# A change to a kernel

A Trainium2 kernel in raw Bass. Each change is traced through the code before it is run; then its result is given, and at the end why.

## The inputs

From the reference program:

~~~python
D_MODEL = 1024
BATCH = 1
SEQ = 512
DEPTH = 1
GRID_W = 64
CTX_LEN = 256
N_MIXERS = 4
D_FF = 4 * D_MODEL
N_MOD = 6
EPS = 1e-6
CONV_W = 3
HG_HEAD_DIM = 128
HG_HEADS = D_MODEL // HG_HEAD_DIM
HG_CHUNK = 32
S5_GROUP = 16
S5_GROUPS = D_MODEL // S5_GROUP
S5_STATE = 64
S5_DT_MIN = 1e-3
S5_DT_MAX = 1e-1
NA_HEADS = 16
NA_HEAD_DIM = D_MODEL // NA_HEADS
NA_ROWS = 8
NA_COLS = 16
NA_STRIP = 2 * NA_COLS
DEPTH_2 = 2
N_ATTN_HEADS = 8
HEAD_DIM = D_MODEL // 16
ATTN_DIM = N_ATTN_HEADS * HEAD_DIM
Q_BLOCK = 128
FORGET_BIAS_MEAN = 3.0
POOL_WINDOWS = (2, 4, 8, 16)
N_POOL_GROUPS = len(POOL_WINDOWS)
POOL_GROUP_DIM = D_MODEL // 8
POOL_DIM = N_POOL_GROUPS * POOL_GROUP_DIM
EVEN_IN_DIM = 3 * ATTN_DIM + N_ATTN_HEADS + POOL_DIM
EVEN_MIX_DIM = ATTN_DIM + POOL_DIM
CONV_DIM = D_MODEL
CONV_WIDTH = 31
D_FF_2 = 2816
FFN_CONV_WIDTH = 3
N_EVEN = (DEPTH_2 + 1) // 2
N_ODD = DEPTH_2 // 2
_drawn_inputs = setup_inputs
def setup_inputs(seed=0):
    out = dict(first_inputs(seed))
    for name, value in second_inputs(seed + 1).items():
        if name != "x":
            out[name + "_2"] = value
    return out
def setup_inputs(seed=0):
    import zlib
    import numpy as np
    out = dict(_drawn_inputs(seed))
    spreads = {}
    factors = {'norm_gains': 3.136,
     'even_q_norm_g_2': 6.268,
     'even_k_norm_g_2': 4.957,
     'odd_dw_b_2': 3.386,
     'odd_ln_b_2': 6.951,
     'ffn_conv_b_2': 3.341,
     'odd_norm_g_2': 3.405,
     'odd_ln_g_2': 3.218}
    for name, (base, spread) in spreads.items():
        noise = np.random.default_rng([zlib.crc32(name.encode()), seed]).standard_normal(out[name].shape)
        drawn = base * np.exp(spread * noise) if base else spread * noise
        out[name] = jnp.asarray(drawn.astype(out[name].dtype))
    for name, factor in factors.items():
        out[name] = (out[name] * factor).astype(out[name].dtype)
    return out
~~~

## The kernel

This version passes the check below. Parts that the changes do not touch are left out, as marked.

~~~python
from contextlib import ExitStack
import concourse.bass as bass
from concourse import mybir
F32 = mybir.dt.float32
F32R = mybir.dt.float32r
ALU = mybir.AluOpType
ACT = mybir.ActivationFunctionType
AX = mybir.AxisListType
ds = bass.ds
P = 128
T = 512
TB = T // P
D = 1024
DC = D // P
F1 = 4 * D
F2 = 2816
NG = F2 // P
HEADS, DH = 8, 64
WINDOWS = (2, 4, 8, 16)
WINDOW_STEPS = sum(w.bit_length() - 1 + w - 1 for w in WINDOWS)
TAPS = 31
PADU = TAPS - 1
TAPS_PE = (0, 3, 4, 4, 4, 5, 9, 13)
TAPS_ADD = (10, 10, 10, 10, 10, 10, 9, 7)
TAPS_EARLY = 10
TAPS_DVE = tuple(TAPS - a - b for a, b in zip(TAPS_PE, TAPS_ADD))
RING = 6
POOL_SUMS = 4
EPS = 1e-6
UW = 256
MASKED = 1e30
LN_EXP, SILU, SIGMOID = "natural_log_exp_and_others", "silu_and_others", "sigmoid_and_others"
U_SCIN, U_SCOUT, U_MLP = 0, 12, 16
U_EVEN = U_MLP + 32
U_EOUT = U_EVEN + 8
U_PW1 = U_EOUT + 4 + 34
U_PW2 = U_PW1 + 8
U_FFN = (U_EOUT + 4, U_PW2 + 4)
U_END = U_FFN[1] + 34
GROUPS = ((0, 4, 8), (4, 4, 8), (8, 3, 6))
ROWS, TILE_ROWS = {}, []
# ... lines 42 to 52 left out
VT = len(TILE_ROWS)
TILE_COL = [sum(TILE_ROWS[:t]) for t in range(VT)]
S_EPS, S_BF, S_CS, S_MOD, S_DUMP = 0, 1, 2, 10, 58
S_MN, S_RS, S_RR = 112, 120, 128
S_GS0, S_MG0, S_GS1, S_MG1, S_Q8, S_RT = 66, 74, 82, 90, 98, 100
ST_X0, ST_Y0, ST_X1, ST_Y1, ST_X2, ST_F0, ST_X3, ST_F1 = range(8)
def summed(a):
    return (a // 2 + 1, (a + 1) // 2) if a < 8 else (a - 3, 4)
def window_mods(u):
    first = 8 + u + (u + 2) // 3
    return range(first, first + (2 if u % 3 == 0 else 1))
def scaled_tap(n, k):
    return sum(TAPS_ADD[:n]) + k
def added_tap(n, k):
    return scaled_tap(n, k) - n - 1
SUMMED_BY_PE = (ST_X1, ST_X2)
def summed_before(stat):
    return stat - sum(other < stat for other in SUMMED_BY_PE)
ROOT_LATE = (ST_X2, ST_F0, ST_F1)
def program(nc, i, out):
    ctx = ExitStack()
    with ctx:
        base = (nc.sbuf_base + 63) // 64 * 64
        def at(name, kib, shape, dt=F32):
            return nc.alloc_sbuf_tensor_at(name, shape, dt, offset=base + int(kib * 1024))
        def sem(name):
            return ctx.enter_context(nc.semaphore(name))
        X = at("X", 0, [P, DC, T])
        XH = at("XH", 16, [P, DC, T], F32R)
        XL = at("XL", 32, [P, DC, T], F32R)
        OT = at("OT", 16, [P, TB, T])
        PS = at("PS", 24, [P, 4, T])
        HH = at("HH", 48, [P, 8, T], F32R)
        HL = at("HL", 64, [P, 8, T], F32R)
        VROW = at("VROW", 48, [P, VT, P])
        CR = at("CR", 48, [97, HEADS, T])
        UP = at("UP", 64, [P, 4, 16 + T])
        PA = at("PA", 72.5, [P, 2, 16 + T])
        RAW = at("RAW", 80, [P, 2, 8, UW])
        WH = at("WH", 96, [P, 2, 8, UW], F32R)
        WL = at("WL", 112, [P, 2, 8, UW], F32R)
        Y = at("Y", 128, [P, DC, T])
        XROW = at("XROW", 128, [P, TB, D])
        QK = at("QK", 128, [P, 8, T])
        UPAD = at("UPAD", 128, [P, DC, PADU + T])
        VCOL = at("VCOL", 145, [P, sum(TILE_ROWS)])
        MACC = at("MACC", 148.5, [P, 6 * D])
        SQT = at("SQT", 148.5, [P, 8, T])
        V = at("V", 164.5, [P, TB, T])
        CV = at("CV", 148.5, [P, DC, T])
        ARAW = at("ARAW", 172.5, [P, 2, 8, UW])
        FRAW = at("FRAW", 172.5, [P, 8, P])
        FH = at("FH", 176.5, [P, 8, P], F32R)
        FL = at("FL", 180.5, [P, 8, P], F32R)
        DG = at("DG", 172.5, [P, 2, max(TAPS_PE), P])
        PIVOT = at("PIVOT", 186.5, [P, T])
        CP = at("CP", 48, [P, 8, T])
        PRD = at("PRD", 64, [P, RING, T])
        SQS = at("SQS", 76, [P, T])
        WP = at("WP", 184.5, [P, 4, P])
        QS = at("QS", 172.5, [97, 2, T])
        KS = at("KS", 176.5, [97, 2, T])
        PR = at("PR", 180.5, [P, 2, T])
        PT = at("PT", 188.5, [P, 2, T])
        TA = at("TA", 188.5, [P, 2, T])
        TF = at("TF", 192.5, [P, 2, T])
        CA = at("CA", 188.5, [8, 2, 256 + T])
        ZP = at("ZP", 196.5, [P, 2, 2 + T])
        R = at("R", 200.75, [P, T])
        SQ = at("SQ", 202.75, [P, T])
        IDENT = at("IDENT", 204.75, [P, P])
        ONES = at("ONES", 205.25, [P, P])
        BD = at("BD", 205.75, [P, P])
        MASK = at("MASK", 206.25, [P, P])
        small = at("small", 206.75, [P, 136])
        PS_ = ctx.enter_context(nc.psum_tensor("PSUM", [P, 8, T], F32))
        ST_BANK, COL_BANK = 4, 5
        S_BANKS = (2, 3, 6, 7)
        TURN_BANKS, LAST_BANKS = (6, 7, 4, 5), (2, 3, 6, 7)
        TAP_BANKS, SUM_BANK, SQUARE_BANK = ((4, 5), (6, 7)), 4, 5
        def col(name, k=0, n=1):
            t, r = ROWS[name]
            return VCOL[:, ds(k + (TILE_COL[t] + r), n)] if not isinstance(k, int) else \
                VCOL[:, TILE_COL[t] + r + k:TILE_COL[t] + r + k + n]
        def sc_(k, n=1):
            return small[:, k:k + n]
        s_raw = [sem("unit_loaded_even"), sem("unit_loaded_odd")]
# ... lines 140 to 144 left out
        s_vin0, s_vin, s_vin2 = sem("first_vectors_loaded"), sem("vectors_loaded"), sem("bf_loaded")
        s_const, s_const0 = sem("constants_ready"), sem("constants_cleared")
        s_xt, s_xe, s_vt, s_ve = sem("x_turned"), sem("x_copied"), sem("vectors_turned"), sem("vectors_copied")
        s_cs, s_sm = sem("silu_c"), sem("small_vector_step")
        s_ar = [sem("mod_weights_even"), sem("mod_weights_odd")]
# ... lines 150 to 168 left out
        a_t, a_tc, a_o, a_oe = (sem("attn_" + x) for x in ("turned", "copied", "out", "out_copied"))
        a_ot, a_h = sem("attn_out_turned"), sem("attn_out_hi")
        g_s, g_u, g_v, g_o, g_d, g_m = (sem("conf_" + x) for x in
                                        ("sigmoid", "input", "tap", "scaled_sum_added", "diagonals", "taps_pe"))
        g_p, g_a, g_x, g_z, g_n, g_c, g_k = (sem("conf_" + x) for x in
                                             ("scaled_taps", "scaled_taps_added", "chunk", "first_chunks_centred",
                                              "first_mean", "first_mean_copied", "minus_mean_weights"))
# ... lines 176 to 183 left out
        def wview(name, layer=0):
            return i[name][layer].rearrange("(k p) n -> p k n", p=P)
        @block.sync
        def _(sp):
            def load(u, j, w, c0, k0=0, kn=8):
                if not (isinstance(u, int) and u < 2):
                    sp.wait_ge(s_lo, u * 2 - 2)
                sp.dma_start(RAW[:, j, 0:kn, :], w[:, k0:k0 + kn, ds(c0, UW)]).then_inc(s_raw[j], 16)
            def load_mod(a):
                if a in (3, 5, 7, 9):
                    sp.wait_ge(s_ap, summed(a - 2)[1])
                elif a >= 2:
                    sp.wait_ge(s_ad, summed(a - 2)[0])
                sp.dma_start(ARAW[:, a % 2], ada[:, :, a * UW:a * UW + UW]).then_inc(s_ar[a % 2], 16)
            ada = wview("ada_w")
            x_rows = i["x"][0].rearrange("(b p) d -> p b d", p=P)
            def rows(name, ap, n):
                t, r = ROWS[name]
                sp.dma_start(VROW[r:r + n, t, :], ap).then_inc(s_vin if t else s_vin0, 16)
            def r128(ap):
                return ap.rearrange("(r p) -> r p", p=P)
# ... lines 205 to 209 left out
            load_mod(1)
            sp.dma_start(XROW[:, :, :], x_rows).then_inc(s_xin, 16)
            rows("even_norm", r128(i["even_norm_g_2"][0]), 8)
            rows("odd_norm", r128(i["odd_norm_g_2"][0]), 8)
# ... lines 214 to 273 left out
            def feed_forward(layer):
                up, down = wview("ffn_w_up_2", layer), wview("ffn_w_down_2", layer)
                u = U_FFN[layer]
                for first, steps, kn in GROUPS:
                    with sp.Fori(0, steps) as it:
                        load(it * 2 + u, 0, up, it * UW + first * UW)
                        load(it * 2 + (u + 1), 1, up, it * UW + (F2 + first * UW))
                    u += 2 * steps
                    with sp.Fori(0, 2) as it:
                        for j in range(2):
                            load(it * 2 + (u + j), j, down, it * (2 * UW) + j * UW, 2 * first, kn)
                    u += 4
# ... lines 286 to 295 left out
            feed_forward(1)
            rows_out = out[0].rearrange("(b p) d -> p b d", p=P)
            for n in range(3):
                sp.wait_ge(s_yc, 2 * n + 4)
                sp.dma_start(rows_out[:, :, n * UW:n * UW + UW], XROW[:, :, n * UW:n * UW + UW]).then_inc(s_out, 16)
            for b in range(TB):
                sp.wait_ge(s_ya, b + 1)
                sp.dma_start(out[0, b * P:b * P + P, 3 * UW:D], XROW[:, b, 3 * UW:D]).then_inc(s_out, 16)
            sp.wait_ge(s_out, 16 * (3 + TB))
        @block.gpsimd
        def _(pool):
            for m, v in ((IDENT, 0.0), (ONES, 1.0), (BD, 0.0), (MASK, 0.0)):
                pool.memset(m[:, :], v).then_inc(s_const0, 1)
            pool.memset(sc_(S_EPS), EPS).then_inc(s_const, 1)
            pool.wait_ge(s_const0, 4)
            pool.affine_select(out=IDENT[:, :], in_=IDENT[:, :], compare_op=ALU.not_equal, fill=1.0, base=0,
                               pattern=[[-1, P]], channel_multiplier=1).then_inc(s_const, 1)
            pool.affine_select(out=MASK[:, :], in_=MASK[:, :], compare_op=ALU.is_ge, fill=MASKED, base=0,
                               pattern=[[-1, P]], channel_multiplier=1).then_inc(s_const, 1)
            for h in range(2):
                pool.wait_ge(s_const, 3 + h)
                pool.memset(BD[h * DH:h * DH + DH, h * DH:h * DH + DH], 1.0).then_inc(s_const, 1)
            pool.wait_ge(s_const, 5)
            pool.memset(ZP[:, :, 0:1], 0.0).then_inc(s_const, 1)
            pool.wait_ge(s_const, 6)
            pool.memset(ZP[:, :, T + 1:T + 2], 0.0).then_inc(s_const, 1)
            pool.wait_ge(s_mm, U_MLP + 32)
            pool.memset(UP[:, :, 0:16], 0.0).then_inc(s_zero, 1)
            pool.wait_ge(e_u, 4)
            pool.wait_ge(s_mm, U_EVEN + 8)
# ... lines 326 to 331 left out
                    dst = PS[:, g, :] if last else PA[:, step % 2, lo:]
                    if step:
                        pool.wait_ge(e_w, step)
                    pool.tensor_tensor(dst, src[:, lo:], src[:, lo - have:16 + T - have], ALU.add).then_inc(e_w, 1)
                    src, have, step = PA[:, step % 2, :], 2 * have, step + 1
            for g, w in enumerate(WINDOWS):
                for t in range(w - 1):
                    pool.wait_ge(e_w, step)
                    pool.tensor_scalar(PS[:, g, t:t + 1], PS[:, g, t:t + 1], float(w) / (t + 1), 0.0,
                                       ALU.mult, ALU.add).then_inc(e_w, 1)
                    step += 1
            pool.wait_ge(a_s, 8 * (HEADS // 2))
            pool.memset(MASK[:, :], -1.0 / P).then_inc(g_k, 1)
            def add_scaled(n):
                for k in range(1, TAPS_ADD[n]):
                    before = added_tap(n, k)
                    pool.wait_ge(g_p, scaled_tap(n, k) + 1)
                    if before:
                        pool.wait_ge(g_a, before)
                    pool.tensor_tensor(CP[:, n, :], CP[:, n, :], PRD[:, before % RING, :], ALU.add).then_inc(g_a, 1)
            def add_sums(n):
                pool.wait_ge(g_x, n + 1)
                pool.wait_ge(n_p, n - 1)
                pool.tensor_tensor(SQ[:, :], SQ[:, :], CV[:, n, :], ALU.add).then_inc(n_p, 1)
                pool.wait_ge(n_q, n + 1)
                pool.wait_ge(n_b, n - 1)
                pool.tensor_tensor(SQS[:, :], SQS[:, :], TA[:, n % 2, :], ALU.add).then_inc(n_b, 1)
# ... lines 359 to 361 left out
            pool.wait_ge(g_c, 1)
            pool.tensor_tensor(CP[:, 0, :], CV[:, 0, :], PIVOT[:, :], ALU.add).then_inc(g_z, 1)
            pool.tensor_tensor(CV[:, 1, :], CV[:, 1, :], PIVOT[:, :], ALU.add).then_inc(g_z, 1)
            add_scaled(4)
            pool.wait_ge(g_z, 2)
            pool.tensor_tensor(SQ[:, :], CP[:, 0, :], CV[:, 1, :], ALU.add).then_inc(n_p, 1)
            pool.wait_ge(n_q, 2)
            pool.tensor_tensor(SQS[:, :], TA[:, 0, :], TA[:, 1, :], ALU.add).then_inc(n_b, 1)
# ... lines 370 to 376 left out
        def _(act):
            def hi_half(u, j, half, kn=8):
                if half == 0:
                    if not (isinstance(u, int) and u < 2):
                        act.wait_ge(s_mm, u - 1)
                    act.wait_ge(s_raw[j], (u - j) * 8 + 16)
                    if isinstance(u, int) and U_PW1 <= u < U_PW2:
                        act.wait_ge(s_gate[j], (u - U_PW1 - j) * 8 + 16)
                a, b = (0, 4) if half == 0 else (4, kn)
                act.activation(WH[:, j, a:b, :], RAW[:, j, a:b, :], ACT.Copy).then_inc(s_hi, 1)
            def prep_late(u):
                hi_half(u, 1, 0)
                hi_half(u, 1, 1)
            def square(stat, m, src):
                q = 8 * stat + m
                act.wait_ge(s_xu, q + 1)
                if m_at_least(m, 2):
                    if stat in SUMMED_BY_PE:
                        act.wait_ge(s_sqp, 7 * SUMMED_BY_PE.index(stat) + m - 1)
                    else:
                        act.wait_ge(s_sqa, m + (9 * summed_before(stat)))
                act.activation(TF[:, m % 2 if isinstance(m, int) else 0, :], src, ACT.Square).then_inc(s_sqr, 1)
            def m_at_least(m, n):
                return not isinstance(m, int) or m >= n
            def rms(stat, scale):
                act.wait_ge(s_ss, stat + 1)
                act.activation(R[:, :], PS_[:, ST_BANK, :], ACT.Ln, bias=sc_(S_EPS), scale=scale).then_inc(s_ln, 1)
                act.wait_ge(s_ln, stat + 1)
                act.activation(R[:, :], R[:, :], ACT.Exp, scale=-0.5).then_inc(s_r, 1)
            def split_shift(m, gs, sh):
                for c in range(DC):
                    act.wait_ge(sp_t, 8 * m + c + 1)
                    act.activation(TF[:, c % 2, :], TA[:, c % 2, :], ACT.Identity, scale=sc_(gs + c),
                                   bias=sc_(sh + c)).then_inc(sp_y, 1)
                    act.wait_ge(sp_y, 8 * m + c + 1)
                    act.activation(XH[:, c, :], TF[:, c % 2, :], ACT.Copy).then_inc(sp_h, 1)
            def split(m, gain, k):
                for c in range(DC):
                    act.wait_ge(sp_t, 8 * m + c + 1)
                    act.activation(XH[:, c, :], TA[:, c % 2, :], ACT.Copy, scale=col(gain, k + c)).then_inc(sp_h, 1)
            def split_unscaled(stat, c, gain, k):
                act.wait_ge(s_xu, 8 * stat + c + 1)
                act.activation(XH[:, c, :], X[:, c, :], ACT.Copy, scale=col(gain, k + c)).then_inc(sp_g, 1)
            act.wait_ge(s_ve, 1)
            act.activation(sc_(S_CS, 8), col("c", 0, 8), ACT.Silu).then_inc(s_cs, 1)
# ... lines 422 to 431 left out
            for u in range(12):
# ... lines 433 to 441 left out
                if u % 3 == 2:
                    for c in range(2):
                        n = 2 * step + c
                        act.wait_ge(c_g, n + 1)
                        act.activation(HH[:, n, :], TA[:, c, :], ACT.Copy).then_inc(c_h, 1)
            for u in range(12, 16):
                if u < 15:
# ... lines 449 to 486 left out
            act.wait_ge(s_fw, 16)
            act.activation(FH[:, :, :], FRAW[:, :, :], ACT.Copy).then_inc(s_fh, 1)
            for c in range(DC):
                split_unscaled(ST_X2, c, "even_norm", 0)
# ... lines 491 to 518 left out
            def decay_rows(n):
                act.wait_ge(e_cr, 32)
                act.wait_ge(a_qk, 2 * n + 2)
                act.activation(QS[64:65, n % 2, :], CR[64:65, n, :], ACT.Copy).then_inc(a_row, 1)
                act.activation(KS[96:97, n % 2, :], CR[96:97, n, :], ACT.Copy).then_inc(a_row, 1)
            decay_rows(0)
            decay_rows(1)
            for s in range(4 * HEADS + 2):
# ... lines 527 to 533 left out
                if s >= 2:
                    k, n = s - 2, ((s - 2) % 4 + 1) * P
                    act.wait_ge(a_t, k + 1)
                    if k >= 2:
                        act.wait_ge(a_o, k - 1)
                    act.activation(PT[:, k % 2, 0:n], PS_[:, 4 + k % 2, 0:n], ACT.Copy).then_inc(a_tc, 1)
                if s % 4 == 1 and 5 <= s < 4 * HEADS - 4:
                    decay_rows(s // 4 + 1)
            for c in range(4):
                act.wait_ge(a_ot, 16)
                act.activation(HH[:, c, :], PS_[:, c, :], ACT.Copy).then_inc(a_h, 1)
            for g in range(4):
                act.wait_ge(s_pm, g + 1)
                act.activation(HH[:, 4 + g, :], PS_[:, 4 + g, :], ACT.Copy, scale=col("pool_scale", g)).then_inc(e_ph, 1)
            def out_window(stat, u, n, gain, k):
                for c in range(2):
                    split_unscaled(stat, n + c, gain, k)
                    square(stat, n + c, X[:, n + c, :])
                hi_half(u + 2, u % 2, 0)
                hi_half(u + 2, u % 2, 1)
# ... lines 554 to 556 left out
            def turned_copy(nth, n):
                b = nth % 2 * 2
                act.wait_ge(s_yt, nth + 1)
                act.activation(XROW[:, b:b + 2, n * UW:n * UW + UW],
                               PS_[:, TURN_BANKS[nth % 4], :].rearrange("p (b n) -> p b n", b=2), ACT.Copy
                               ).then_inc(s_yc, 1)
            def feed_forward(layer, next_stat):
# ... lines 564 to 566 left out
                for first, steps, kn in GROUPS:
                    with act.Fori(0, steps) as it:
                        for j, half in ((0, 0), (1, NG)):
                            hi_half(it * 2 + (u + 2 + j), j, 0)
                            for c in range(2):
# ... lines 572 to 575 left out
                                act.activation(TA[:, c, :], ZP[:, c, 2:T + 2], ACT.Identity,
                                               scale=col(f"fw{layer}2", it * 2 + (half + 2 * first + c)),
                                               bias=col(f"fb{layer}", it * 2 + (half + 2 * first + c))).then_inc(f_t, 1)
                            hi_half(it * 2 + (u + 2 + j), j, 1)
                            for c in range(2):
# ... lines 581 to 583 left out
                                else:
                                    act.wait_ge(f_p, it * 2 + (t0 // 2 + 2 * first + c + 1))
                                    act.activation(HH[:, ds(it * 2 + c, 1), :], TF[:, c:c + 1, :], ACT.Copy).then_inc(f_h, 1)
                    u += 2 * steps
                    last = first + steps == 11
# ... lines 589 to 593 left out
                    else:
                        if next_stat is not None:
                            act.preload_act_table_set(LN_EXP)
                        else:
                            for half in range(2):
                                turned_copy(half, 3)
                        for v in range(u, u + 4):
                            if v + 2 < U_END and not (next_stat is not None and v == u + 3):
# ... lines 602 to 612 left out
            def square_chunk(n):
                if n < 2:
                    act.wait_ge(g_z, n + 1)
                else:
                    act.wait_ge(g_x, n + 1)
                    if n <= POOL_SUMS + 2:
                        act.wait_ge(n_b, max(1, n - 2))
                    else:
                        act.wait_ge(n_s, n - POOL_SUMS - 2)
                act.activation(TA[:, n % 2, :], CV[:, n, :] if n else CP[:, 0, :], ACT.Square).then_inc(n_q, 1)
            act.preload_act_table_set(SIGMOID)
            for n in range(DC):
                j = n % 2
                act.wait_ge(s_mm, U_PW1 + n + 1)
                if n >= 2:
                    act.wait_ge(g_u, n - 1)
                act.activation(TF[:, j, :], PS_[:, 2 * j + 1, :], ACT.Sigmoid).then_inc(g_s, 1)
                hi_half(U_PW1 + n + 2, j, 0)
                hi_half(U_PW1 + n + 2, j, 1)
                if n >= 3:
                    act.wait_ge(g_m, n - 2)
                for k in range(TAPS_PE[n]):
                    act.activation(DG[:, j, k, :], IDENT[:, :], ACT.Copy,
                                   scale=col("dw_w0", 8 * (TAPS - TAPS_PE[n] + k) + n)).then_inc(g_d, 1)
                if n == 2:
                    act.wait_ge(g_n, 1)
                    act.activation(PIVOT[:, :], PS_[:, TAP_BANKS[0][0], :], ACT.Copy).then_inc(g_c, 1)
                if n == DC - 1:
                    square_chunk(5)
                act.wait_ge(g_u, n + 1)
                for k in range(TAPS_ADD[n]):
                    if n == DC - 1 and k == 5:
                        square_chunk(6)
                    tap, before = TAPS_DVE[n] + k, added_tap(n, k)
                    if k and before >= RING:
                        act.wait_ge(g_a, before - RING + 1)
                    act.activation(PRD[:, before % RING, :] if k else CP[:, n, :], UPAD[:, n, tap:tap + T], ACT.Copy,
                                   scale=col("dw_w0", 8 * tap + n)).then_inc(g_p, 1)
                if n == 4:
# ... lines 652 to 667 left out
            for c in range(DC):
                act.wait_ge(n_t, c + 1)
                if c >= 2:
                    act.wait_ge(s_x, 48 + c - 1)
                act.activation(TF[:, c % 2, :], CV[:, c, :] if c else CP[:, 0, :], ACT.Silu, scale=col("ln_g", c),
                               bias=col("ln_b", c)).then_inc(n_a, 1)
                act.wait_ge(n_a, c + 1)
                act.activation(HH[:, c, :], TF[:, c % 2, :], ACT.Copy).then_inc(n_h, 1)
            act.preload_act_table_set(LN_EXP)
            for u in range(U_PW2, U_PW2 + 4):
# ... lines 678 to 684 left out
        def _(dve):
            tt, stt = dve.tensor_tensor, dve.scalar_tensor_tensor
            def lo_half(u, j, half, kn=8):
                dve.wait_ge(s_hi, u * 2 + (half + 1))
                a, b = (0, 4) if half == 0 else (4, kn)
                tt(WL[:, j, a:b, :], RAW[:, j, a:b, :], WH[:, j, a:b, :].bitcast(F32), ALU.subtract).then_inc(s_lo, 1)
            def prep_late(u):
                lo_half(u, 1, 0)
                lo_half(u, 1, 1)
            def clear_sum(stat):
                dve.memset(SQ[:, :], 0.0).then_inc(s_sqa, 1)
            def add_square(stat, m):
                dve.wait_ge(s_sqr, 8 * stat + m + 1)
                dve.wait_ge(s_sqa, 9 * summed_before(stat) + 1 + m)
                tt(SQ[:, :], SQ[:, :], TF[:, m % 2, :], ALU.add).then_inc(s_sqa, 1)
            def banks(j, c):
                return PS_[:, 2 * j + c, :]
            def mod_unit(a):
                dve.wait_ge(s_ar[a % 2], 16 * (a // 2 + 1))
                dst = MACC[:, a * UW:a * UW + UW]
                for k in range(8):
                    w, s = ARAW[:, a % 2, k, :], sc_(S_CS + k)
                    if k == 0:
                        dve.tensor_scalar(dst, w, s, None, ALU.mult).then_inc(s_as, 1)
                        continue
                    dve.wait_ge(s_as, 7 * (summed(a)[0] - 1) + k)
                    stt(dst, w, s, dst, ALU.mult, ALU.add).then_inc(s_as if k < 7 else s_ad, 1)
            def split(m, gs=None, gain=None, k=0):
                dve.wait_ge(s_r, (ST_X0, ST_X1, ST_X3)[m] + 1)
                def scaled(c):
                    tt(TA[:, c % 2, :], X[:, c, :], R[:, :], ALU.mult).then_inc(sp_t, 1)
# ... lines 716 to 728 left out
            def lo_unscaled(stat, c, gain, k):
                dve.wait_ge(sp_g, 8 * ROOT_LATE.index(stat) + c + 1)
                stt(XL[:, c, :], X[:, c, :], col(gain, k + c), XH[:, c, :].bitcast(F32), ALU.mult, ALU.subtract
                    ).then_inc(s_x, 1)
            def post_norm(stat, nth, gate, gain=None):
                dve.wait_ge(s_r, stat + 1)
                def scaled(c):
                    tt(TA[:, c % 2, :], Y[:, c, :], R[:, :], ALU.mult).then_inc(s_pn, 1)
# ... lines 737 to 746 left out
                if gain is not None:
                    lo_unscaled(stat + 1, DC - 1, gain, 0)
            def residual_window(u, j, n, stat=None, dst=X, first=False, prep=True, gain=None, k=0):
                dve.wait_ge(s_mm, u + 1)
                for c in range(2):
# ... lines 752 to 771 left out
            for t in range(VT):
                n = TILE_ROWS[t]
                dve.wait_ge(s_vt, t + 1)
                dve.tensor_copy(VCOL[:, TILE_COL[t]:TILE_COL[t] + n], PS_[:, 6 + t % 2, 0:n]).then_inc(s_ve, 1)
                if t == 0:
                    dve.wait_ge(s_const, 7)
# ... lines 778 to 926 left out
            def scaled_head(n):
                lo, hi, pair = n % 2 * DH, n % 2 * DH + DH, n // 2
                if n >= 2:
                    dve.wait_ge(a_s, 4 * n - 4)
                stt(QS[0:DH, n % 2, :], QK[lo:hi, pair, :], small[lo:hi, S_Q8:S_Q8 + 1], SQT[lo:hi, pair, :],
                    ALU.mult, ALU.mult).then_inc(a_qk, 1)
                stt(KS[0:DH, n % 2, :], QK[lo:hi, pair + 4, :], col("k_g")[lo:hi, :], SQT[lo:hi, pair + 4, :],
                    ALU.mult, ALU.mult).then_inc(a_qk, 1)
# ... lines 935 to 1020 left out
            def pw1_window(n):
                j = n % 2
                dve.wait_ge(s_mm, U_PW1 + n + 1)
                dve.wait_ge(g_s, n + 1)
                tt(UPAD[:, n, PADU:], PS_[:, 2 * j, :], TF[:, j, :], ALU.mult).then_inc(g_u, 1)
                dve.wait_ge(g_u, n + 1)
                dve.tensor_copy(sc_(S_DUMP), sc_(S_EPS)).then_inc(s_ev, 1)
                lo_half(U_PW1 + n + 2, j, 0)
                lo_half(U_PW1 + n + 2, j, 1)
            def taps(n):
                done, single = sum(TAPS_DVE[:n]), n == DC - 1
                a, b = (PS_[:, bank, :] for bank in TAP_BANKS[n % 2])
                for tap in range(TAPS_DVE[n]):
                    if tap == TAPS_EARLY and n + 1 < DC:
                        pw1_window(n + 1)
                    src, w = UPAD[:, n, tap:tap + T], col("dw_w0", 8 * tap + n)
                    if tap == 0:
                        dve.tensor_scalar(b, src, w, col("dw_b", n), ALU.mult, ALU.add).then_inc(g_v, 1)
                        continue
                    if tap == 1 and n == 0:
                        dve.tensor_scalar(a, src, w, None, ALU.mult).then_inc(g_v, 1)
                        continue
                    if tap == 1 and not single:
                        dve.wait_ge(g_m, n)
                    if single:
                        dve.wait_ge(g_v, done + tap)
                    elif tap >= 2:
                        dve.wait_ge(g_v, done + (tap - 1))
                    acc = a if tap % 2 and not single else b
                    stt(acc, src, w, acc, ALU.mult, ALU.add).then_inc(g_v, 1)
                dve.wait_ge(g_v, done + TAPS_DVE[n])
                dve.wait_ge(g_a, added_tap(n, TAPS_ADD[n]))
                tt(CP[:, n, :], b, CP[:, n, :], ALU.add).then_inc(g_o, 1)
                dve.wait_ge(g_o, n + 1)
                if single:
                    dve.wait_ge(g_m, n)
                tt(CV[:, n, :], a, CP[:, n, :], ALU.add).then_inc(g_x, 1)
            dve.wait_ge(s_zero, 5)
            pw1_window(0)
# ... lines 1060 to 1064 left out
            def chunk(c):
                return CV[:, c, :] if c else CP[:, 0, :]
            def centred(c):
                stt(chunk(c), PS_[:, SUM_BANK, :], -1.0 / D, chunk(c), ALU.mult, ALU.add).then_inc(n_c, 1)
            def normed(c):
                dve.wait_ge(n_c, c + 1)
                tt(chunk(c), chunk(c), R[:, :], ALU.mult).then_inc(n_t, 1)
# ... lines 1072 to 1089 left out
            for b in range(TB):
                dve.wait_ge(s_yr, b + 1)
                tt(XROW[:, b, 3 * UW:D], PS_[:, LAST_BANKS[b], 0:UW], XROW[:, b, 3 * UW:D], ALU.add).then_inc(s_ya, 1)
        @block.tensor
        def _(pe):
            def product(u, j, mh, ml, kn=8, ready=None, base_=0, stat=None):
                if not (isinstance(u, int) and u < 2):
                    pe.wait_ge(s_ev, u - 1)
                for k in range(kn):
                    if k == 0 or k == 4:
                        pe.wait_ge(s_lo, u * 2 + (k // 4 + 1))
                    pe.wait_ge(ready, base_ + k + 1)
                    if stat is not None and k == 5:
                        channel_sum(stat)
                    for c in range(2):
                        wh, wl = (w[:, j, k, c * P:c * P + P] for w in (WH, WL))
                        o = PS_[:, 2 * j + c, :]
                        pe.matmul(o, wh, mh[:, k, :], start=(k == 0), stop=False)
                        pe.matmul(o, wh, ml[:, k, :], start=False, stop=False)
                        mm = pe.matmul(o, wl, mh[:, k, :], start=False, stop=(k == kn - 1))
                mm.then_inc(s_mm, 1)
            def x_units(u0, n, base_):
                with pe.Fori(0, n // 2) as it:
                    for j in range(2):
                        product(it * 2 + (u0 + j), j, XH, XL, 8, s_x, base_)
            def h_units(u0, n, base_, kn=8):
                with pe.Fori(0, n // 2) as it:
                    for j in range(2):
                        product(it * 2 + (u0 + j), j, HH, HL, kn, s_h, base_)
            def keep_busy(n, bank=7):
                for _ in range(n):
                    pe.matmul(PS_[:, bank, :], IDENT[:, :], VCOL[:, 0:T], start=True, stop=True)
            def channel_sum(stat):
                pe.wait_ge(s_sqa, 9 * summed_before(stat) + 9)
                if stat:
                    pe.wait_ge(s_r, stat)
                pe.matmul(PS_[:, ST_BANK, :], ONES[:, :], SQ[:, :], start=True, stop=True).then_inc(s_ss, 1)
            def square_to_sum(stat, m):
                pe.wait_ge(s_sqr, 8 * stat + m + 1)
                pe.matmul(PS_[:, ST_BANK, :], ONES[:, :], TF[:, m % 2, :], start=(m == 0), stop=(m == DC - 1)
                          ).then_inc(s_sqp if m < DC - 1 else s_ss, 1)
            def channel_sum_of_squares(stat):
                pe.wait_ge(s_r, stat)
                for m in range(DC):
                    square_to_sum(stat, m)
            def mod_product(a):
                pe.wait_ge(s_ar[a % 2], 16 * (a // 2 + 1))
                pe.wait_ge(s_cs, 1)
                for n in range(2):
                    for k in range(8):
                        mm = pe.matmul(PS_[:, COL_BANK, 2 * a + n:2 * a + n + 1], ARAW[:, a % 2, k, n * P:n * P + P],
                                       sc_(S_CS + k), start=(k == 0), stop=(k == 7))
                mm.then_inc(s_ap, 1)
            pe.wait_ge(s_const, 7)
            pe.wait_ge(s_vin0, 16 * 4)
            for t in range(VT):
                n = TILE_ROWS[t]
                if t == 1:
                    pe.wait_ge(s_vin, 16 * (7 + 4 + 2 + 8))
                if t >= 2:
                    pe.wait_ge(s_ve, t - 1)
                pe.transpose(PS_[:, 6 + t % 2, 0:n], VROW[0:n, t, :], IDENT[0:n, 0:n]).then_inc(s_vt, 1)
                if t == 0:
                    pe.wait_ge(s_xin, 16)
                    for c in range(DC):
                        if c >= 4:
                            pe.wait_ge(s_xe, c - 3)
                        for b in range(TB):
                            tr = pe.transpose(PS_[:, c % 4, b * P:b * P + P], XROW[:, b, c * P:c * P + P], IDENT[:, :])
                        tr.then_inc(s_xt, 1)
                    mod_product(1)
                    channel_sum(ST_X0)
            for a in (3, 5, 7):
                mod_product(a)
            pe.wait_ge(s_ad, 4)
            for n in (0, 1, 4, 5, 8, 9, 12, 13):
                mm = pe.matmul(PS_[:, COL_BANK, n:n + 1], MACC[:, n * P:n * P + P], ONES[:, 0:1], start=True, stop=True)
            mm.then_inc(s_ac, 1)
            pe.wait_ge(s_xe, 8)
            pe.wait_ge(s_ve, VT)
            keep_busy(2)
            for u in range(12):
                product(u, u % 2, XH, XL, 8, s_x, 0)
            for u in range(12, 16):
                if u == 14:
                    pe.wait_ge(s_ad, 20)
                    pe.wait_ge(s_sm, 1)
                    for n in range(16, 48):
                        mm = pe.matmul(PS_[:, COL_BANK, n:n + 1], MACC[:, n * P:n * P + P], ONES[:, 0:1], start=True,
                                       stop=True)
                    mm.then_inc(s_ac, 1)
                product(u, u % 2, HH, HL, 8, s_h, 0)
            keep_busy(2)
# ... lines 1183 to 1196 left out
            for k in range(8):
# ... lines 1198 to 1200 left out
                o = PS_[:, COL_BANK, :]
                pe.matmul(o, FH[:, k, :], XH[:, k, :], start=(k == 0), stop=False)
                pe.matmul(o, FH[:, k, :], XL[:, k, :], start=False, stop=False)
                mm = pe.matmul(o, FL[:, k, :], XH[:, k, :], start=False, stop=(k == 7))
                if k == 7:
                    mm.then_inc(s_f, 1)
                for c in range(2):
                    wh, wl = (w[:, 0, k, c * P:c * P + P] for w in (WH, WL))
# ... lines 1209 to 1212 left out
                if k == 7:
                    mm.then_inc(s_mm, 1)
                square_to_sum(ST_X2, k)
            product(U_EVEN + 1, 1, XH, XL, 8, s_x, 16)
            pe.wait_ge(s_r, ST_X2 + 1)
            for b in range(TB):
                mm = pe.matmul(PS_[:, ST_BANK, b:b + 1], R[0:1, b * P:b * P + P], ONES[0:1, 0:1], start=True, stop=True)
            mm.then_inc(s_rt, 1)
            for j in range(2):
                product(U_EVEN + 2 + j, j, XH, XL, 8, s_x, 16)
            def head_sums(n0):
                for n in (n0, n0 + 1):
                    pe.wait_ge(e_sq, n + 1)
                    if n >= 2:
                        pe.wait_ge(e_ln, n - 1)
                    pe.matmul(PS_[:, 6 + n % 2, :], BD[:, :], SQT[:, n, :], start=True, stop=True).then_inc(s_hn, 1)
            for j in range(2):
                u = U_EVEN + 4 + j
                pe.wait_ge(s_ev, u - 1)
                pe.wait_ge(s_lo, 2 * u + 2)
                for b in range(TB):
                    o = PS_[:, 2 * j + b // 2, b % 2 * UW:b % 2 * UW + UW]
                    for k in range(8):
                        xh, xl = (x[:, k, b * P:b * P + P] for x in (XH, XL))
                        pe.matmul(o, xh, WH[:, j, k, :], start=(k == 0), stop=False)
                        pe.matmul(o, xl, WH[:, j, k, :], start=False, stop=False)
                        mm = pe.matmul(o, xh, WL[:, j, k, :], start=False, stop=(k == 7))
                mm.then_inc(s_mm, 1)
                head_sums(2 * j)
            for j in range(2):
# ... lines 1243 to 1247 left out
            pe.wait_ge(e_r, 8)
            pe.wait_ge(s_ev, U_EVEN + 8)
            keep_busy(3, 2)
            for s in range(4 * HEADS + 3):
                if s < 4 * HEADS:
                    h, qb, n = s // 4, s % 4, (s % 4 + 1) * P
                    pe.wait_ge(a_qk, 2 * h + 2)
                    pe.wait_ge(a_row, 2 * h + 2)
                    if s >= 4:
                        pe.wait_ge(a_e, s - 3)
                    bank = PS_[:, S_BANKS[s % 4], :]
                    pe.matmul(bank[:, 0:n], QS[:, h % 2, qb * P:qb * P + P], KS[:, h % 2, 0:n], start=True, stop=True)
                    pe.matmul(bank[:, n - P:n], IDENT[:, :], MASK[:, :], start=False, stop=True,
                              skip_group_check=True).then_inc(a_s, 1)
                if 2 <= s < 4 * HEADS + 2:
                    k = s - 2
                    pe.wait_ge(a_e, k + 1)
                    if k >= 2:
                        pe.wait_ge(a_tc, k - 1)
                    for b in range(k % 4 + 1):
                        tr = pe.transpose(PS_[:, 4 + k % 2, b * P:b * P + P], PR[:, k % 2, b * P:b * P + P], IDENT[:, :])
                    tr.then_inc(a_t, 1)
                if s >= 3:
                    k = s - 3
                    pe.wait_ge(a_tc, k + 1)
                    if k >= 2:
                        pe.wait_ge(a_oe, k - 1)
                    for b in range(k % 4 + 1):
                        mm = pe.matmul(PS_[:, k % 2, 0:DH], PT[:, k % 2, b * P:b * P + P],
                                       V[:, b, k // 4 * DH:k // 4 * DH + DH], start=(b == 0), stop=(b == k % 4))
                    mm.then_inc(a_o, 1)
            pe.wait_ge(a_oe, 32)
            for c in range(4):
                for b in range(TB):
                    pe.transpose(PS_[:, c, b * P:b * P + P], OT[:, b, c * P:c * P + P], IDENT[:, :]).then_inc(a_ot, 1)
            pe.wait_ge(s_wp, 16)
            for g in range(4):
                pe.wait_ge(e_mx, g + 1)
                pe.matmul(PS_[:, 4 + g, :], WP[:, g, :], UP[:, g, 16:], start=True, stop=True).then_inc(s_pm, 1)
            pe.wait_ge(s_x, 26)
            for u in range(U_EOUT, U_EOUT + 4):
                product(u, u % 2, HH, HL, 8, s_x, 24)
            def feed_forward(layer):
                u, h = U_FFN[layer], 40 + 22 * layer
                for first, steps, kn in GROUPS:
                    if first == 0:
                        product(u, 0, XH, XL, 8, s_x, 32 if layer == 0 else 56, (ST_F0, ST_F1)[layer])
# ... lines 1295 to 1298 left out
                    u += 2 * steps
                    if layer == 0 or first + steps < 11:
                        h_units(u, 4, h + 2 * first, kn)
                    else:
                        last_columns(u, h + 2 * first, kn)
                    u += 4
            def turned(nth, n):
                for half in range(2):
                    bank = TURN_BANKS[(nth + half) % 4]
                    for b in range(2):
                        for c in range(2):
                            tr = pe.transpose(PS_[:, bank, b * UW + c * P:b * UW + c * P + P],
                                              X[:, 2 * n + c, (2 * half + b) * P:(2 * half + b) * P + P], IDENT[:, :])
                    tr.then_inc(s_yt, 1)
            def last_columns(u, base_, kn):
                pe.wait_ge(s_ev, u - 6)
                turned(0, 3)
                product(u, u % 2, HH, HL, kn, s_h, base_)
                product(u + 1, (u + 1) % 2, HH, HL, kn, s_h, base_)
                pe.wait_ge(s_ev, u + 1)
                turned(2, 0)
                product(u + 2, u % 2, HH, HL, kn, s_h, base_)
                pe.wait_ge(s_ev, u + 2)
                pe.wait_ge(s_yc, 2)
                turned(4, 1)
                j = (u + 3) % 2
                pe.wait_ge(s_lo, (u + 3) * 2 + 2)
                for b in range(TB):
                    if b == 2:
                        pe.wait_ge(s_ev, u + 3)
                        pe.wait_ge(s_yc, 4)
                        turned(6, 2)
                    if b >= 2:
                        pe.wait_ge(s_yc, b + 3)
                    o = PS_[:, LAST_BANKS[b], 0:UW]
                    for k in range(kn):
                        xh, xl = (x[:, k, b * P:b * P + P] for x in (HH, HL))
                        pe.matmul(o, xh, WH[:, j, k, :], start=(k == 0), stop=False)
                        pe.matmul(o, xl, WH[:, j, k, :], start=False, stop=False)
                        mm = pe.matmul(o, xh, WL[:, j, k, :], start=False, stop=(k == kn - 1))
                    mm.then_inc(s_yr, 1)
            feed_forward(0)
            keep_busy(2)
            channel_sum(ST_X3)
            keep_busy(3)
            def taps(n):
                first = sum(TAPS_PE[:n])
                o = PS_[:, TAP_BANKS[n % 2][0], :]
                pe.wait_ge(g_u, n + 1)
                if n >= 2:
                    pe.wait_ge(g_x, n - 1)
                    pe.wait_ge(g_c, 1)
                for k in range(TAPS_PE[n]):
                    pe.wait_ge(g_d, first + (k + 1))
                    tap = TAPS - TAPS_PE[n] + k
                    mm = pe.matmul(o, DG[:, n % 2, k, :], UPAD[:, n, tap:tap + T], start=(k == 0),
                                   stop=(n == 1 and k == TAPS_PE[n] - 1))
                if n >= 2:
                    mm = pe.matmul(o, MASK[:, :], CV[:, 0, :], start=False, stop=True)
                mm.then_inc(g_m, 1)
            def unit_with_taps(n):
                u, j = U_PW1 + n, n % 2
                pe.wait_ge(s_ev, u - 1)
                for k in range(8):
                    if k == 0 or k == 4:
                        pe.wait_ge(s_lo, u * 2 + (k // 4 + 1))
                    if k == 4 and n >= 2:
                        taps(n - 1)
                    pe.wait_ge(s_x, 40 + k + 1)
                    for c in range(2):
                        wh, wl = (w[:, j, k, c * P:c * P + P] for w in (WH, WL))
                        o = PS_[:, 2 * j + c, :]
                        pe.matmul(o, wh, XH[:, k, :], start=(k == 0), stop=False)
                        pe.matmul(o, wh, XL[:, k, :], start=False, stop=False)
                        mm = pe.matmul(o, wl, XH[:, k, :], start=False, stop=(k == 7))
                mm.then_inc(s_mm, 1)
            pe.wait_ge(g_k, 1)
            for n in range(DC):
                unit_with_taps(n)
                if n == 2:
                    pe.wait_ge(g_x, 1)
                    pe.matmul(PS_[:, TAP_BANKS[0][0], :], MASK[:, :], CV[:, 0, :], start=True, stop=True
                              ).then_inc(g_n, 1)
            taps(DC - 1)
            pe.wait_ge(g_x, DC - 1)
            pe.wait_ge(n_p, POOL_SUMS)
            pe.matmul(PS_[:, SUM_BANK, :], ONES[:, :], SQ[:, :], start=True, stop=False)
            pe.wait_ge(n_b, POOL_SUMS)
            pe.matmul(PS_[:, SQUARE_BANK, :], ONES[:, :], SQS[:, :], start=True, stop=False)
            for n in range(POOL_SUMS + 1, DC):
                pe.wait_ge(g_x, n + 1)
                mm = pe.matmul(PS_[:, SUM_BANK, :], ONES[:, :], CV[:, n, :], start=False, stop=(n == DC - 1))
                if n == DC - 1:
                    mm.then_inc(n_1, 1)
                pe.wait_ge(n_q, n + 1)
                pe.matmul(PS_[:, SQUARE_BANK, :], ONES[:, :], TA[:, n % 2, :], start=False, stop=(n == DC - 1)
                          ).then_inc(n_s, 1)
            def two_units(u, base_):
# ... lines 1397 to 1399 left out
                for first, last, units in ((0, 5, (0, 1)), (5, 8, (0,)), (5, 8, (1,))):
                    for k in range(first, last):
                        pe.wait_ge(s_x, base_ + k + 1)
                        for j in units:
                            for c in range(2):
                                wh, wl = (w[:, j, k, c * P:c * P + P] for w in (WH, WL))
                                o = PS_[:, 2 * j + c, :]
                                pe.matmul(o, wh, HH[:, k, :], start=(k == 0), stop=False)
                                pe.matmul(o, wh, HL[:, k, :], start=False, stop=False)
                                mm = pe.matmul(o, wl, HH[:, k, :], start=False, stop=(k == 7))
                    if last == 8:
                        mm.then_inc(s_mm, 1)
            keep_busy(4, TAP_BANKS[1][1])
            two_units(U_PW2, 48)
            for j in range(2):
                product(U_PW2 + 2 + j, j, HH, HL, 8, s_x, 48)
            feed_forward(1)
_INS = ["x", "c", "ada_w", "ada_b", "norm_gains", "mlp_w_in", "mlp_w_out", "sc_w_in", "sc_conv", "sc_w_out",
# ... lines 1418 to 1421 left out
def kernel(**inputs):
    import numpy as _np
    import concourse.bacc as _bacc
    from concourse.bass_utils import run_bass_kernel_spmd as _run
    nc = _bacc.Bacc("TRN2", target_bir_lowering=False, num_devices=1)
    arrays, args = {}, {}
    for name in _INS:
        a = _np.ascontiguousarray(inputs[name])
        arrays[f"in_{name}"] = a
        args[name] = nc.dram_tensor(f"in_{name}", a.shape, mybir.dt.from_np(a.dtype), kind="ExternalInput").ap()
    out = nc.dram_tensor("out", (1, T, D), F32, kind="ExternalOutput").ap()
# ... lines 1433 to 1436 left out
~~~

## The check

Each version is built for the chip and then run in the instruction-level simulator with its race detector on. The run must end, and the outputs must be finite and agree with the reference within bounds. A version can fail by a data race, a semaphore race, a deadlock, NaN or inf, wrong values, a read of memory that it has not written, or a refusal by the build. The simulator fills memory that was never written with NaN and refuses most reads of bytes that still belong to an earlier tile.

## Change 1, to the kernel above

~~~diff
--- before.py
+++ after.py
@@ -120,10 +120,10 @@
         ZP = at("ZP", 196.5, [P, 2, 2 + T])
         R = at("R", 200.75, [P, T])
         SQ = at("SQ", 202.75, [P, T])
-        IDENT = at("IDENT", 204.75, [P, P])
+        IDENT = at("IDENT", 204.75, [P, P], F32R)
         ONES = at("ONES", 205.25, [P, P])
         BD = at("BD", 205.75, [P, P])
-        MASK = at("MASK", 206.25, [P, P])
+        MASK = at("MASK", 206.25, [P, P], F32R)
         small = at("small", 206.75, [P, 136])
         PS_ = ctx.enter_context(nc.psum_tensor("PSUM", [P, 8, T], F32))
         ST_BANK, COL_BANK = 4, 5
@@ -305,12 +305,12 @@
         @block.gpsimd
         def _(pool):
             for m, v in ((IDENT, 0.0), (ONES, 1.0), (BD, 0.0), (MASK, 0.0)):
-                pool.memset(m[:, :], v).then_inc(s_const0, 1)
+                pool.memset(m[:, :].bitcast(F32), v).then_inc(s_const0, 1)
             pool.memset(sc_(S_EPS), EPS).then_inc(s_const, 1)
             pool.wait_ge(s_const0, 4)
-            pool.affine_select(out=IDENT[:, :], in_=IDENT[:, :], compare_op=ALU.not_equal, fill=1.0, base=0,
+            pool.affine_select(out=IDENT[:, :], in_=IDENT[:, :].bitcast(F32), compare_op=ALU.not_equal, fill=1.0, base=0,
                                pattern=[[-1, P]], channel_multiplier=1).then_inc(s_const, 1)
-            pool.affine_select(out=MASK[:, :], in_=MASK[:, :], compare_op=ALU.is_ge, fill=MASKED, base=0,
+            pool.affine_select(out=MASK[:, :], in_=MASK[:, :].bitcast(F32), compare_op=ALU.is_ge, fill=MASKED, base=0,
                                pattern=[[-1, P]], channel_multiplier=1).then_inc(s_const, 1)
             for h in range(2):
                 pool.wait_ge(s_const, 3 + h)
@@ -341,7 +341,7 @@
                                        ALU.mult, ALU.add).then_inc(e_w, 1)
                     step += 1
             pool.wait_ge(a_s, 8 * (HEADS // 2))
-            pool.memset(MASK[:, :], -1.0 / P).then_inc(g_k, 1)
+            pool.memset(MASK[:, :].bitcast(F32), -1.0 / P).then_inc(g_k, 1)
             def add_scaled(n):
                 for k in range(1, TAPS_ADD[n]):
                     before = added_tap(n, k)
@@ -632,7 +632,7 @@
                 if n >= 3:
                     act.wait_ge(g_m, n - 2)
                 for k in range(TAPS_PE[n]):
-                    act.activation(DG[:, j, k, :], IDENT[:, :], ACT.Copy,
+                    act.activation(DG[:, j, k, :], IDENT[:, :].bitcast(F32), ACT.Copy,
                                    scale=col("dw_w0", 8 * (TAPS - TAPS_PE[n] + k) + n)).then_inc(g_d, 1)
                 if n == 2:
                     act.wait_ge(g_n, 1)
@@ -1118,7 +1118,7 @@
                         product(it * 2 + (u0 + j), j, HH, HL, kn, s_h, base_)
             def keep_busy(n, bank=7):
                 for _ in range(n):
-                    pe.matmul(PS_[:, bank, :], IDENT[:, :], VCOL[:, 0:T], start=True, stop=True)
+                    pe.matmul(PS_[:, bank, :], IDENT[:, :].bitcast(F32), VCOL[:, 0:T], start=True, stop=True)
             def channel_sum(stat):
                 pe.wait_ge(s_sqa, 9 * summed_before(stat) + 9)
                 if stat:
@@ -1148,14 +1148,14 @@
                     pe.wait_ge(s_vin, 16 * (7 + 4 + 2 + 8))
                 if t >= 2:
                     pe.wait_ge(s_ve, t - 1)
-                pe.transpose(PS_[:, 6 + t % 2, 0:n], VROW[0:n, t, :], IDENT[0:n, 0:n]).then_inc(s_vt, 1)
+                pe.transpose(PS_[:, 6 + t % 2, 0:n], VROW[0:n, t, :], IDENT[0:n, 0:n].bitcast(F32)).then_inc(s_vt, 1)
                 if t == 0:
                     pe.wait_ge(s_xin, 16)
                     for c in range(DC):
                         if c >= 4:
                             pe.wait_ge(s_xe, c - 3)
                         for b in range(TB):
-                            tr = pe.transpose(PS_[:, c % 4, b * P:b * P + P], XROW[:, b, c * P:c * P + P], IDENT[:, :])
+                            tr = pe.transpose(PS_[:, c % 4, b * P:b * P + P], XROW[:, b, c * P:c * P + P], IDENT[:, :].bitcast(F32))
                         tr.then_inc(s_xt, 1)
                     mod_product(1)
                     channel_sum(ST_X0)
@@ -1265,7 +1265,7 @@
                     if k >= 2:
                         pe.wait_ge(a_tc, k - 1)
                     for b in range(k % 4 + 1):
-                        tr = pe.transpose(PS_[:, 4 + k % 2, b * P:b * P + P], PR[:, k % 2, b * P:b * P + P], IDENT[:, :])
+                        tr = pe.transpose(PS_[:, 4 + k % 2, b * P:b * P + P], PR[:, k % 2, b * P:b * P + P], IDENT[:, :].bitcast(F32))
                     tr.then_inc(a_t, 1)
                 if s >= 3:
                     k = s - 3
@@ -1279,7 +1279,7 @@
             pe.wait_ge(a_oe, 32)
             for c in range(4):
                 for b in range(TB):
-                    pe.transpose(PS_[:, c, b * P:b * P + P], OT[:, b, c * P:c * P + P], IDENT[:, :]).then_inc(a_ot, 1)
+                    pe.transpose(PS_[:, c, b * P:b * P + P], OT[:, b, c * P:c * P + P], IDENT[:, :].bitcast(F32)).then_inc(a_ot, 1)
             pe.wait_ge(s_wp, 16)
             for g in range(4):
                 pe.wait_ge(e_mx, g + 1)
@@ -1308,7 +1308,7 @@
                     for b in range(2):
                         for c in range(2):
                             tr = pe.transpose(PS_[:, bank, b * UW + c * P:b * UW + c * P + P],
-                                              X[:, 2 * n + c, (2 * half + b) * P:(2 * half + b) * P + P], IDENT[:, :])
+                                              X[:, 2 * n + c, (2 * half + b) * P:(2 * half + b) * P + P], IDENT[:, :].bitcast(F32))
                     tr.then_inc(s_yt, 1)
             def last_columns(u, base_, kn):
                 pe.wait_ge(s_ev, u - 6)
@@ -1354,7 +1354,7 @@
                     mm = pe.matmul(o, DG[:, n % 2, k, :], UPAD[:, n, tap:tap + T], start=(k == 0),
                                    stop=(n == 1 and k == TAPS_PE[n] - 1))
                 if n >= 2:
-                    mm = pe.matmul(o, MASK[:, :], CV[:, 0, :], start=False, stop=True)
+                    mm = pe.matmul(o, MASK[:, :].bitcast(F32), CV[:, 0, :], start=False, stop=True)
                 mm.then_inc(g_m, 1)
             def unit_with_taps(n):
                 u, j = U_PW1 + n, n % 2
@@ -1377,7 +1377,7 @@
                 unit_with_taps(n)
                 if n == 2:
                     pe.wait_ge(g_x, 1)
-                    pe.matmul(PS_[:, TAP_BANKS[0][0], :], MASK[:, :], CV[:, 0, :], start=True, stop=True
+                    pe.matmul(PS_[:, TAP_BANKS[0][0], :], MASK[:, :].bitcast(F32), CV[:, 0, :], start=True, stop=True
                               ).then_inc(g_n, 1)
             taps(DC - 1)
             pe.wait_ge(g_x, DC - 1)
~~~

### Trace

1. Hunks in order.
- `IDENT` (204.75 KiB) and `MASK` (206.25 KiB) become `F32R`, still `[P, P]`.
- Pool's four memsets write through `.bitcast(F32)`; `s_const0`.
- Both `affine_select` calls read through `.bitcast(F32)` and write the `F32R` view; `s_const`.
- `pool.memset(MASK..., -1.0 / P)` writes through `.bitcast(F32)`; `g_k`.
- ACT's `DG[:, j, k, :]` copy reads `IDENT` as F32; `g_d`.
- `keep_busy` reads `IDENT` as F32; bank 7, 2 or `TAP_BANKS[1][1]` in the printed calls.
- The transposes of `VROW` (banks 6, 7), `XROW` (0 to 3), `PR` (4, 5), `OT` (0 to 3) and `X` (`TURN_BANKS`) read `IDENT` as F32.
- The two matmuls of `MASK` with `CV[:, 0, :]` read `MASK` as F32; `g_m`, `g_n`.
- Not in the diff, but altered by the declarations: `pe.matmul(bank[:, n - P:n], IDENT[:, :], MASK[:, :], start=False, stop=True, skip_group_check=True)` now has two float32r operands.

2. Space. The kernel itself reads float32r tensors as 4-byte floats, as in `WH[:, j, a:b, :].bitcast(F32)`. A row of 128 elements is 512 bytes, 0.5 KiB. `IDENT` runs from 204.75 to 205.25 KiB, where `ONES` starts. `MASK` runs from 206.25 to 206.75 KiB, where `small` starts. No address or size moves.

3. Semaphores. No wait or increment is added, removed or renumbered. `s_const0` reaches 4 after the memsets, and `pool.wait_ge(s_const0, 4)` stands before both `affine_select` calls. `s_const` counts 1 (eps), 2 and 3 (the selects), 4 and 5 (`BD`), 6 and 7 (`ZP`). PE's `pe.wait_ge(s_const, 7)` precedes its first read of `IDENT`. Can the later memset overwrite `MASK` under a score matmul? `a_s` gets one increment per trip, s = 0 to 31, attached to the mask matmul. `pool.wait_ge(a_s, 8 * (HEADS // 2))` asks for 32, so all readers are complete. `pe.wait_ge(g_k, 1)` orders the later reads. A race or a deadlock has no new source.

4. Is a float32r matmul operand left unconverted? PE reads in the printed code: `keep_busy` pairs F32 `IDENT` with F32 `VCOL`. The five transposes pair F32 data with F32 `IDENT`. `taps` and the `g_n` matmul pair F32 `MASK` with F32 `CV`. The score mask matmul pairs float32r with float32r. No printed matmul mixes the two types. Lines 1183 to 1196, 1243 to 1247 and others of the PE block are left out, and nothing is assumed about them.

5. The mask matmul by hand. At s = 0: n = 128, bank 2, the scores go to columns 0:128 and the mask adds into 0:128. At s = 13: qb = 1, n = 256, bank `S_BANKS[1]` = 3, mask into 128:256. At s = 31: n = 512, bank 7, mask into 384:512. The first matmul has `start=True` and writes all 128 partitions (QS gives 128 columns). The Trainium skill, "PSUM — Partial Sum Buffer", states that a matmul without the first flag adds where the written bit is set. The score matmul has just set those bits, so the mask adds. The dtype does not enter that rule.

6. Values. `IDENT` holds 0.0 and 1.0, exact at any mantissa width. `MASK` holds 0.0 and `MASKED` = 1e30. A rounding of 1e30 leaves a number near 1e30, far below the fp32 maximum of about 3.4e38. Each output element gets 1.0 times one entry plus zeros, so unmasked entries receive 0.0 and masked ones stay masked. After the second memset `MASK` holds -1/128 = -2^-7, written and read as F32, exact. The transposes and `DG` read the same 0.0 and 1.0 as before, provided the float32r write of 1.0 leaves the fp32 pattern. The `lo_half` subtraction relies on that same reading. Neither NaN nor wrong values follow.

7. Who writes the bytes, and as which type? For the float32r tensors whose writers are printed, the write names the float32r view, as in `act.activation(WH[:, j, a:b, :], ...)`, `tt(WL[:, j, a:b, :], ...)`, `act.activation(XH[:, c, :], ...)`, `stt(XL[:, c, :], ...)`, `act.activation(FH[:, :, :], ...)`. The bitcast appears only on reads. The change departs from this in two ways. First, the memsets write `IDENT` and `MASK`, tensors now consumed by a float32r matmul, through an F32 view: once each at the start, and `MASK` again after attention. Second, the float32r-typed writers are GpSimd `affine_select` instructions, where the printed float32r writers so far run on ScalarE and VectorE.

8. First departure. `affine_select(out=IDENT[:, :], ...)` names the whole `[P, P]` tile as output, and so does the one for `MASK`. In time, the last writer before the float32r matmul is therefore a float32r write, and the F32 memset of -1/128 comes after trip s = 31 by step 3. In execution order the matmul consumes only float32r-written bytes. By tensor, both `IDENT` and `MASK` have an F32-typed writer beside a float32r consumer. Whether the build judges by tensor or by last writer, the Trainium skill does not say. This stays open.

9. Second departure. Is a float32r output legal for `affine_select` on GpSimd? The operands are in SBUF, 4-byte aligned (204.75 × 1024 = 209664, 206.25 × 1024 = 211200, on a base rounded to 64), with no PSUM access. The instruction now has an F32 input and a float32r output. The Trainium skill, "DMA: Bandwidth & Descriptors", treats a float32r destination as a cast, which marks it as a distinct type and not a label. On this instruction's output types the Trainium skill does not say. No printed line closes the question.

10. Neighbours on PE. The float32r mask matmul follows an F32 score matmul into the same bank and precedes F32 transposes at s ≥ 2. The printed order already puts F32 matmuls such as `square_to_sum` and `channel_sum` between float32r products on other banks. New here is a float32r add onto an F32 result within one bank, after `stop=True`; `skip_group_check=True` is still set on it. Step 5 shows the accumulation holds by the bits alone.

11. Weighing. Steps 2 to 6 close space, ordering, unwritten reads and values by printed lines. What remains lies wholly at build time and would be met before any simulation, on every schedule: the F32-typed memsets into tensors that a float32r matmul consumes (step 8), and the float32r output on GpSimd's `affine_select` (step 9). Both break the pattern that every printed float32r writer follows, and neither is closed by a line. If the build accepts both, the run should pass, the riskiest access being the mask matmul, closed by `pe.wait_ge(s_const, 7)` and `pool.wait_ge(a_s, 8 * (HEADS // 2))`. With two independent open points on operand type, a refusal by the build is forecast as somewhat more likely than a pass.

Verdict before the run: the build refuses it (chance of passing: 42 in 100).

### Result

The version passed the check. It also gave the right result on a Trainium2 chip.

## Why change 1 passed

A near version read memory that it had not written, or went out of bounds:

~~~text
RuntimeError: Attempt to read data for sbuf tensor IDENT_92 (id: 49) accessed memory that's potentially conflicting with
  - IDENT_R_93 (line 77, 
~~~

From that version to this one (the hunks that bear on the fault; 9 others are left out):

~~~diff
--- before.py
+++ after.py
@@ -121,10 +121,8 @@
         R = at("R", 200.75, [P, T])
         SQ = at("SQ", 202.75, [P, T])
-        IDENT = at("IDENT", 204.75, [P, P])
-        IDENT_R = at("IDENT_R", 204.75, [P, P], F32R)
+        IDENT = at("IDENT", 204.75, [P, P], F32R)
         ONES = at("ONES", 205.25, [P, P])
         BD = at("BD", 205.75, [P, P])
-        MASK = at("MASK", 206.25, [P, P])
-        MASK_R = at("MASK_R", 206.25, [P, P], F32R)
+        MASK = at("MASK", 206.25, [P, P], F32R)
         small = at("small", 206.75, [P, 136])
         PS_ = ctx.enter_context(nc.psum_tensor("PSUM", [P, 8, T], F32))
@@ -308,10 +306,10 @@
         def _(pool):
             for m, v in ((IDENT, 0.0), (ONES, 1.0), (BD, 0.0), (MASK, 0.0)):
-                pool.memset(m[:, :], v).then_inc(s_const0, 1)
+                pool.memset(m[:, :].bitcast(F32), v).then_inc(s_const0, 1)
             pool.memset(sc_(S_EPS), EPS).then_inc(s_const, 1)
             pool.wait_ge(s_const0, 4)
-            pool.affine_select(out=IDENT_R[:, :], in_=IDENT[:, :], compare_op=ALU.not_equal, fill=1.0, base=0,
+            pool.affine_select(out=IDENT[:, :], in_=IDENT[:, :].bitcast(F32), compare_op=ALU.not_equal, fill=1.0, base=0,
                                pattern=[[-1, P]], channel_multiplier=1).then_inc(s_const, 1)
-            pool.affine_select(out=MASK_R[:, :], in_=MASK[:, :], compare_op=ALU.is_ge, fill=MASKED, base=0,
+            pool.affine_select(out=MASK[:, :], in_=MASK[:, :].bitcast(F32), compare_op=ALU.is_ge, fill=MASKED, base=0,
                                pattern=[[-1, P]], channel_multiplier=1).then_inc(s_const, 1)
             for h in range(2):
@@ -1151,5 +1149,5 @@
                 if t >= 2:
                     pe.wait_ge(s_ve, t - 1)
-                pe.transpose(PS_[:, 6 + t % 2, 0:n], VROW[0:n, t, :], IDENT[0:n, 0:n]).then_inc(s_vt, 1)
+                pe.transpose(PS_[:, 6 + t % 2, 0:n], VROW[0:n, t, :], IDENT[0:n, 0:n].bitcast(F32)).then_inc(s_vt, 1)
                 if t == 0:
                     pe.wait_ge(s_xin, 16)
@@ -1260,5 +1258,5 @@
                     bank = PS_[:, S_BANKS[s % 4], :]
                     pe.matmul(bank[:, 0:n], QS[:, h % 2, qb * P:qb * P + P], KS[:, h % 2, 0:n], start=True, stop=True)
-                    pe.matmul(bank[:, n - P:n], IDENT_R[:, :], MASK_R[:, :], start=False, stop=True,
+                    pe.matmul(bank[:, n - P:n], IDENT[:, :], MASK[:, :], start=False, stop=True,
                               skip_group_check=True).then_inc(a_s, 1)
                 if 2 <= s < 4 * HEADS + 2:
~~~

The change gives the mask matmul float32r operands, while the transposes still read the same bytes as F32. The place most likely to break was the name under which those bytes are written.

`IDENT = at("IDENT", 204.75, [P, P], F32R)` keeps one tensor. The memset writes it through `.bitcast(F32)`, `affine_select(out=IDENT[:, :], ...)` rewrites it, and the transposes read a view of the same tensor. `pe.wait_ge(s_const, 7)` orders TensorE's first read.

The near version placed `IDENT` and `IDENT_R` both at 204.75 KiB and wrote `out=IDENT_R[:, :]`. The bytes then belonged to `IDENT_R`, and the message reports a read of `IDENT_92` conflicting with `IDENT_R_93`. It names no instruction; the reader is likely `pe.transpose(PS_[:, 6 + t % 2, 0:n], VROW[0:n, t, :], IDENT[0:n, 0:n])` at t = 0. That line also stands in the original kernel, where `affine_select` wrote under the name `IDENT`.

The deciding rule comes from the check and the message: the simulator refuses most reads of bytes that still belong to another tensor. The near version on a chip: not run.

That the build accepts F32-view memsets and a float32r `affine_select` output is shown by the result. Both constructs stand in this version, which was also right on a chip.

The trace in hindsight. Step 11 went wrong: "a refusal by the build is forecast as somewhat more likely than a pass". It counted two unknowns as faults, although steps 8 and 9 cited no rule that forbids either construct.

Its claim "Both break the pattern that every printed float32r writer follows" holds for `affine_select` only as to engine and instruction, not as to types. An F32 input with a float32r output is the form of `act.activation(WH[:, j, a:b, :], RAW[:, j, a:b, :], ACT.Copy)`; `affine_select` too names the float32r view as its output and bitcasts only its read.

Step 9 stretched a DMA rule, on which queue may cast, to a compute instruction; no printed DMA touches `IDENT` or `MASK`.

Step 8 had already found that "the last writer before the float32r matmul is therefore a float32r write", over the whole `[P, P]` tile, and left open whether the build judges by tensor or by last writer. No step noted that one tensor name serves every writer and reader. The counts in steps 2, 3, 5 and 9 recount correctly.

To carry over. When one SBUF constant must serve as both F32 and float32r, check that writers and readers use one tensor with `.bitcast` views, not two names at one offset. No run here shows whether the last write before the float32r matmul must use the float32r view. A writer form on which no rule is printed is an open point, not a build refusal.
